# A change to a kernel

A Trainium2 kernel in raw Bass. Each change is traced through the code before it is run; then its result is given, and at the end why.

## The inputs

From the reference program:

~~~python
D_MODEL = 1024
BATCH = 1
SEQ = 256
DEPTH = 2
N_A_LAYERS = DEPTH // 2
N_B_LAYERS = DEPTH - N_A_LAYERS
A_HEADS = 8
A_DK = 128
A_DV = 128
A_KEY_W = A_HEADS * A_DK
A_VAL_W = A_HEADS * A_DV
A_CONV_CH = 2 * A_KEY_W + A_VAL_W
A_IN_W = A_CONV_CH + A_VAL_W + 2 * A_HEADS
CONV_W = 4
CHUNK = 64
B_HEADS = 8
B_DH = 128
B_W = B_HEADS * B_DH
MOBA_BLOCK = 256
MOBA_TOPK = 3
Q_SUB = 32
N_BUCKETS = 32
MAX_DIST = 2048
EPS = 1e-6
N_MIXERS = 2
RET_HEADS = 4
RET_QK_DIM = D_MODEL // RET_HEADS
RET_V_DIM = 2 * D_MODEL // RET_HEADS
RET_QK_WIDTH = RET_HEADS * RET_QK_DIM
RET_WIDTH = RET_HEADS * RET_V_DIM
ROPE_BASE = 10000.0
ATT_HEADS = 16
ATT_HEAD_DIM = 2 * D_MODEL // ATT_HEADS
ATT_WIDTH = ATT_HEADS * ATT_HEAD_DIM
LEFT_CHUNKS = 8
BAND = (LEFT_CHUNKS + 1) * CHUNK
MAX_REL = 2 * CHUNK
N_RET_LAYERS = (DEPTH + 1) // 2
N_ATT_LAYERS = DEPTH // 2
_drawn_inputs = setup_inputs
def setup_inputs(seed=0):
    out = dict(first_inputs(seed))
    for name, value in second_inputs(seed + 1).items():
        if name != "x":
            out[name + "_2"] = value
    return out
def setup_inputs(seed=0):
    import zlib
    import numpy as np
    out = dict(_drawn_inputs(seed))
    spreads = {}
    factors = {'a_norm_g': 4.999,
     'a_out_norm_g': 8.0,
     'kv_norm_g': 8.0,
     'b_norm_g': 8.0,
     'rel_bias': 2.736,
     'final_norm_g': 4.723,
     'att_q_g_2': 7.877,
     'att_k_g_2': 7.725}
    for name, (base, spread) in spreads.items():
        noise = np.random.default_rng([zlib.crc32(name.encode()), seed]).standard_normal(out[name].shape)
        drawn = base * np.exp(spread * noise) if base else spread * noise
        out[name] = jnp.asarray(drawn.astype(out[name].dtype))
    for name, factor in factors.items():
        out[name] = (out[name] * factor).astype(out[name].dtype)
    return out
~~~

## The kernel

This version passes the check below. Parts that the changes do not touch are left out, as marked.

~~~python
import numpy as np
import concourse.bass as bass
from concourse import mybir
from contextlib import ExitStack
P = 128
S = 256
D = 1024
KT = D // P
HEADS = 8
DH = 128
EPS = 1e-6
F32 = mybir.dt.float32
F32R = mybir.dt.float32r
I32 = mybir.dt.int32
U8 = mybir.dt.uint8
ALU = mybir.AluOpType
ACT = mybir.ActivationFunctionType
AX = mybir.AxisListType
NEG = -1e30
COLS = {}
_at = 0
for _name, _n in (("a_norm", 8), ("kv_norm", 8), ("b_norm", 8), ("final_norm", 8), ("norm2", 16), ("ret_gn", 16),
# ... lines 23 to 26 left out
N_COLS = _at
C_IDENT, C_CAUSAL, C_STRICT, C_ONEHOT, N_CONST = 0, 128, 256, 384, 640
LEVELS = 7
N_CHUNKS = 112
RAW = 3
UNITS = 4
ADA_UNITS = 48
JOB_OUT_A, JOB_B, JOB_OUT_B, JOB_C, JOB_OUT_C, JOB_D, JOB_OUT_D, N_JOBS = 16, 20, 36, 40, 64, 68, 100, 104
def chunks_of(job):
    if job < JOB_OUT_C:
        return [job]
    if job < JOB_D:
        return [JOB_OUT_C + 2 * (job - JOB_OUT_C) + h for h in range(2)]
    if job < JOB_OUT_D:
        return [job + 4]
    return [JOB_OUT_D + 4 + 2 * (job - JOB_OUT_D) + h for h in range(2)]
def two_blocks(nc, x_in, wts, ada_w, cols_in, const_in, lmask_in, w_ab, rel_b, rel_d, dtab, pos, out,
               scr_b, scr_d):
    ctx = ExitStack()
    with ctx:
        def sb(name, shape, dt=F32):
            return ctx.enter_context(nc.sbuf_tensor(name, shape, dt))
        def sem(name):
            return ctx.enter_context(nc.semaphore(name))
# ... lines 51 to 53 left out
        hhi = sb("hhi", [P, KT, S], F32R)
        hlo = sb("hlo", [P, KT, S], F32R)
# ... lines 56 to 71 left out
        def col(name, k=0):
            return cols[:, COLS[name] + k:COLS[name] + k + 1]
        def A(at, *shape, parts=P):
            n = int(np.prod(shape))
            v = ar[0:parts, at:at + n]
            if len(shape) == 2:
                v = v.rearrange("p (a b) -> p a b", a=shape[0])
            if len(shape) == 3:
                v = v.rearrange("p (a b c) -> p a b c", a=shape[0], b=shape[1])
            return v
# ... lines 82 to 104 left out
        bias_at = 0
# ... lines 106 to 126 left out
        ps = [ctx.enter_context(nc.psum_tensor(f"ps{i}", [P, 512], F32)) for i in range(8)]
        pj = [ps[0], ps[1]]
        ssb = ps[2]
        def v2(b, w=S):
            return b[:, :].rearrange("p (a b) -> p a b", b=w)
        def group_banks(g):
            return (ps[0], ps[1], ps[7], ps[2]) if g % 2 else (ps[3], ps[4], ps[5], ps[6])
# ... lines 134 to 194 left out
        ada_step_sem = sem("ada_step")
        mod_ok_sem = sem("mod_ok")
        sc_ok_sem = sem("sc_ok")
        m_ok_sem = sem("m_ok")
# ... lines 199 to 223 left out
        def _(sp):
            sp.dma_start(x[:, 0:4, :], x_in[:, 0:4, :]).then_inc(x_in_sem, 16)
            sp.dma_start(x[:, 4:8, :], x_in[:, 4:8, :]).then_inc(x_in_sem, 16)
            sp.dma_start(cols[:, :], cols_in).then_inc(cols_in_sem, 16)
            for c in range(N_CHUNKS):
                if c >= RAW:
                    sp.wait_ge(lo_ok_sem, max(2 * (c - RAW) + 2, 0))
                sp.dma_start(raw[:, c % RAW, :, :].rearrange("p a b -> p (a b)"), wts[c]).then_inc(raw_in[c % RAW], 16)
                if c == 0:
                    sp.dma_start(cst[:, :], const_in).then_inc(const_in_sem, 16)
                    sp.dma_start(A(6144, 8, 16), w_ab).then_inc(ab_in_sem, 16)
                    sp.dma_start(mask_in, lmask_in).then_inc(lmask_in_sem, 16)
                    sp.dma_start(A(8192, 8, parts=32), rel_b).then_inc(rel_in_sem, 16)
                for u in range(ADA_UNITS):
                    if c == (JOB_B + 1 + 3 * u // 4 if u < 24 else JOB_C + 1 + (u - 24)):
                        if u < 2:
                            sp.wait_ge(o_split_sem, 4)
                        else:
                            sp.wait_ge(ada_mul_sem, u - 1)
                        sp.dma_start(ring[:, u % 2, :, :].rearrange("p a b -> p (a b)"), ada_w[u]).then_inc(ada_in[u % 2], 16)
                if c == JOB_C:
                    sp.wait_ge(t_soft_sem, 8)
                    sp.dma_start(posi[:, :], pos.partition_broadcast(P)).then_inc(pos_in_sem, 16)
                    sp.dma_start(dmat[:, :, :], dtab).then_inc(dtab_in_sem, 16)
            for b in range(2):
                sp.wait_ge(bank_free[b], N_JOBS // 2)
            sp.dma_start(out, x[:, :, :]).then_inc(out_ok_sem, 16)
            sp.wait_ge(out_ok_sem, 16)
        @block.gpsimd
        def _(pool):
            pool.memset(ones[:, :], 1.0).then_inc(ones_ok_sem, 1)
            pool.memset(epsc[:, 0:1], EPS).then_inc(ones_ok_sem, 1)
            pool.memset(epsc[:, 1:2], 1.0).then_inc(ones_ok_sem, 1)
            pool.memset(pre[:, :, 0:3], 0.0).then_inc(ones_ok_sem, 1)
            pool.memset(fb[0:8, 256:512], NEG).then_inc(ones_ok_sem, 1)
            pool.memset(rt16[:, 3, :], 1.0).then_inc(ones_ok_sem, 1)
            pool.wait_ge(lmask_in_sem, 16)
            for lv in range(LEVELS):
                pool.tensor_copy(lmask[:, lv, :].rearrange("p (a b) -> p a b", a=4),
                                 mask_in[:, 64 * lv:64 * lv + 64].unsqueeze(1).to_broadcast([P, 4, 64])).then_inc(mask_ok_sem, 1)
            pool.wait_ge(const_in_sem, 16)
            pool.wait_ge(conv_ok_sem, 24)
            pool.tensor_copy(tt[:, :, :], ident.unsqueeze(1).to_broadcast([P, 16, P])).then_inc(tt_ok_sem, 1)
            def ada_unit(u):
                b = ring[:, u % 2, :, :]
                pool.wait_ge(ada_in[u % 2], 16 * (u // 2 + 1))
                pool.tensor_tensor(b, b, sil[:, :].unsqueeze(2).to_broadcast([P, KT, P]), ALU.mult).then_inc(ada_step_sem, 1)
                pool.wait_ge(ada_step_sem, 3 * u + 1)
                pool.tensor_tensor(b[:, 0:4, :], b[:, 0:4, :], b[:, 4:8, :], ALU.add).then_inc(ada_step_sem, 1)
                pool.wait_ge(ada_step_sem, 3 * u + 2)
                pool.tensor_tensor(b[:, 0:2, :], b[:, 0:2, :], b[:, 2:4, :], ALU.add).then_inc(ada_step_sem, 1)
                pool.wait_ge(ada_step_sem, 3 * u + 3)
                if u >= 6:
                    pool.wait_ge(ada_used_sem, u - 5)
                pool.tensor_tensor(ada_sum[:, u % 6, :], b[:, 0, :], b[:, 1, :], ALU.add).then_inc(ada_mul_sem, 1)
            pool.wait_ge(bias_sb_sem, 1)
            pool.dma_start(scr_b.rearrange("p h t -> h p t"), fb[0:8, :].unsqueeze(1).to_broadcast([8, P, 512])).then_inc(scr_out_sem, 16)
            pool.wait_ge(scr_out_sem, 16)
            pool.wait_ge(o_split_sem, 4)
            bias_b = A(bias_at, 8, 384)
            pool.dma_start(bias_b[:, :, 0:256], bass.AP(scr_b.tensor, 127, [[8 * 512 - 1, P], [512, 8], [1, 256]])).then_inc(bias_ok_sem, 16)
            pool.dma_start(bias_b[:, :, 256:384], bass.AP(scr_b.tensor, 255, [[8 * 512 - 1, P], [512, 8], [1, 128]])).then_inc(bias_ok_sem, 16)
            pool.wait_ge(sil_ok_sem, 1)
            for u in range(24):
                ada_unit(u)
            pool.wait_ge(bias_sb_sem, 1)
            pool.dma_start(fb[:, 127:384], rel_d).then_inc(rel_d_in_sem, 16)
            pool.wait_ge(rel_d_in_sem, 16)
            pool.tensor_scalar(fb[:, 0:127], fb[:, 127:254], 0.0, fb[:, 127:128], ALU.mult, ALU.add).then_inc(boot_sem, 1)
            pool.tensor_scalar(fb[:, 384:512], fb[:, 255:383], 0.0, fb[:, 383:384], ALU.mult, ALU.add).then_inc(boot_sem, 1)
            pool.wait_ge(boot_sem, 2)
            pool.dma_start(scr_d.rearrange("p h t -> h p t"), fb[:, :].unsqueeze(1).to_broadcast([16, P, 512])).then_inc(scr_out_sem, 16)
            pool.wait_ge(scr_out_sem, 32)
            for u in range(24, ADA_UNITS):
                ada_unit(u)
            pool.wait_ge(o_split_sem, 12)
            bias_d = A(bias_at, 16, 384)
            for h0 in range(0, 16, 8):
                pool.dma_start(bias_d[:, h0:h0 + 8, 0:256], bass.AP(scr_d.tensor, 127 + 512 * h0, [[16 * 512 - 1, P], [512, 8], [1, 256]])).then_inc(bias_ok_sem, 16)
                pool.dma_start(bias_d[:, h0:h0 + 8, 256:384], bass.AP(scr_d.tensor, 255 + 512 * h0, [[16 * 512 - 1, P], [512, 8], [1, 128]])).then_inc(bias_ok_sem, 16)
            pool.wait_ge(bias_ok_sem, 32 + 64)
            pool.memset(bias_d[0:64, :, 192:256], NEG).then_inc(boot_sem, 1)
            pool.memset(bias_d[0:64, :, 320:384], NEG).then_inc(boot_sem, 1)
        @block.tensor
        def _(pe):
            own_ss = [0]
            def mm(o, l, r, start, stop, skip=True):
                return pe.matmul(o, l, r, start=start, stop=stop, skip_group_check=skip)
            def job(J, form, hi, lo, ready=None):
                bank = v2(pj[J % 2])
                pe.wait_ge(bank_free[J % 2], J // 2)
                cs = chunks_of(J)
                for n, c in enumerate(cs):
                    for half in range(2):
                        unit = 2 * c + half
                        pe.wait_ge(lo_ok_sem, unit + 1)
                        for kk in range(4):
                            k = 4 * half + kk
                            kx = 8 * n + k
                            if ready is not None and k % 2 == 0 and n == 0:
                                pe.wait_ge(h_ok_sem, ready + k // 2 + 1)
                            for t in range(2):
                                w = slice(t * P, t * P + P)
                                for a, (ws, hs) in enumerate(((whi, hi), (whi, lo), (wlo, hi))):
                                    first = n == 0 and k == 0 and t == 0 and a == 0
                                    last = n == len(cs) - 1 and k == KT - 1 and a == 2
                                    if form == "T":
                                        m = mm(bank[:, t, :], ws[:, unit % UNITS, kk, w], hs[:, kx, :], first, last)
                                    else:
                                        m = mm(bank[:, t, :], hs[:, kx, w], ws[:, unit % UNITS, kk, :], first, last)
                        m.then_inc(w_units_sem, 1)
            def sums(src, n, width, cnt_sem, cnt):
                pe.wait_ge(ss_read_sem, own_ss[0])
                for t in range(n):
                    if cnt_sem is not None:
                        pe.wait_ge(cnt_sem, cnt(t))
                    m = mm(ssb[:, 0:width], ones[:, :], src(t), t == 0, t == n - 1)
                m.then_inc(ss_ok_sem, 1)
                own_ss[0] += 1
            def ada(n):
                pe.wait_ge(mod_ok_sem, n)
                for u in range(6 * n, 6 * n + 6):
                    pe.wait_ge(ada_mul_sem, u + 1)
                    mm(ps[7][:, u % 6:u % 6 + 1], ada_sum[:, u % 6, :], ones[:, 0:1], True, True).then_inc(ada_used_sem, 1)
            pe.wait_ge(ones_ok_sem, 6)
            sums(lambda t: xsq_a[:, t, :], 8, S, sq_ok_sem, lambda t: t // 2 + 1)
            pe.wait_ge(const_in_sem, 16)
            def turn_values(i):
                pe.wait_ge(vsil_ok_sem, i + 1)
                pe.wait_ge(vb_ok_sem, i)
                for n in range(4):
                    m = pe.transpose(ps[3][:, n * P:n * P + P], vsil[:, n // 2, (n % 2) * P:(n % 2) * P + P], ident)
                m.then_inc(vT_ok_sem, 1)
            def key_sums(i):
                sums(lambda t: sq_a[:, 2:4, :], 1, 512, qk_sq_sem, lambda t: 2 * i + 2)
            for i in range(4):
                job(3 * i, "T", hhi, hlo, ready=0 if i == 0 else None)
                if i:
                    key_sums(i - 1)
# ... lines 363 to 368 left out
                if i:
                    turn_values(i - 1)
                job(3 * i + 1, "T", hhi, hlo)
                if i == 0:
                    pe.wait_ge(ab_in_sem, 16)
# ... lines 374 to 376 left out
                    pe.wait_ge(rel_in_sem, 16)
                    mm(ps[4][0:8, 0:S], A(8192, 8, parts=32), onehot, True, True).then_inc(bias_ps_sem, 1)
                job(3 * i + 2, "T", hhi, hlo)
                sums(lambda t: sq_a[:, 0:2, :], 1, 512, qk_sq_sem, lambda t: 2 * i + 1)
            job(12, "T", hhi, hlo)
            key_sums(3)
            turn_values(3)
            z_step = [0]
            def z_part():
# ... lines 386 to 393 left out
                for t in range(2):
                    for a, (ws, hs) in enumerate(((whi, hhi), (whi, hlo), (wlo, hhi))):
                        m = mm(v2(pj[J % 2])[:, t, :], ws[:, unit % UNITS, kk, t * P:t * P + P], hs[:, k, :],
                               k == 0 and t == 0 and a == 0, k == KT - 1 and a == 2)
# ... lines 398 to 400 left out
            def keys_turned(c, b0, b1):
                for h in range(8):
                    m = pe.transpose((b0 if h < 4 else b1)[:, (h % 4) * P:(h % 4) * P + P], kh[:, h, c * P:c * P + P], ident)
                m.then_inc(kT_ok_sem, 1)
# ... lines 405 to 431 left out
            for lv in range(LEVELS):
                n = 1 << lv
                for g in range(4):
# ... lines 435 to 437 left out
                    for m4 in range(4):
                        blk = 4 * g + m4
                        T = tt[:, blk, :].rearrange("p (a two b) -> p a two b", two=2, b=n)[:, :, 0, :]
# ... lines 441 to 462 left out
            for g in range(2):
                for n in range(4):
                    h = 4 * g + n
                    m = mm(ps[2 + g][:, n * P:n * P + P], uu[:, h, :], vb[:, h, :], True, True)
                m.then_inc(un_ok_sem, 1)
            for g in range(2):
                for n in range(4):
                    h = 4 * g + n
                    m = mm(ps[4 + g][:, n * P:n * P + P], kbe[:, h, :], uu[:, 8 + h, :], True, True)
                m.then_inc(wt_ok_sem, 1)
            for g in range(2):
                pe.wait_ge(vn_ok_sem, g + 1)
                for n in range(4):
                    h = 4 * g + n
                    m = mm(ps[6 + g][:, n * P:n * P + P], kdec[:, h, :], vn0[:, h, :], True, True)
                m.then_inc(st_ok_sem, 1)
            for g in range(2):
                pe.wait_ge(stv_sem, g + 1)
                pe.wait_ge(wv_sem, g + 1)
                for n in range(4):
                    h = 4 * g + n
                    mm(ps[2 + g][:, n * P:n * P + P], uu[:, 8 + h, :], vb[:, 8 + h, :], n == 0, False)
                    m = mm(ps[2 + g][:, n * P:n * P + P], wt_[:, h, :], st1[:, h, :], False, n == 3)
                m.then_inc(vn1_ok_sem, 1)
            pe.wait_ge(egb_sem, 2)
            for i in range(4):
# ... lines 489 to 491 left out
                for n in range(2):
                    h = 2 * i + n
                    mm(b[:, n * S:n * S + P], vn0[:, h, :], qkd[:, h, :], n == 0, False)
                    mm(b[:, n * S + P:n * S + S], st1[:, h, :], qh[:, h, P:S], False, False)
                    m = mm(b[:, n * S + P:n * S + S], vn1[:, h, :], qkd[:, 8 + h, :], False, n == 1)
                m.then_inc(o_ok_sem, 1)
                sums(lambda t: osq[:, 2 * (i % 2):2 * (i % 2) + 2, :], 1, 512, o_sq_sem, lambda t: i + 1)
            pe.wait_ge(o_split_sem, 4)
            for J in range(JOB_OUT_A, JOB_B):
                job(J, "T", ohi, olo)
            def x_sums(n):
                sums(lambda t: xsq[:, t, :], 8, S, sq_ok_sem, lambda t: 4 * n + t // 2 + 1)
            def attend(J0, pairs, soft0, o0, h_q, h_kv, normed, ready, extra):
                def turn(i):
                    pe.wait_ge(p_soft_sem, soft0 + i + 1)
                    for hh in range(2):
                        pe.wait_ge(pT_v_sem, 2 * (soft0 + i) + hh)
                        for a, c0 in enumerate((256, 0, 128)):
                            m = pe.transpose(ps[5][:, a * P:a * P + P], ts[:, hh, c0:c0 + P], ident)
                        m.then_inc(pT_ok_sem, 1)
                def mix(i):
                    pe.wait_ge(pT_v_sem, 2 * (soft0 + i) + 2)
                    Jv = J0 + 4 * i + 3
                    pe.wait_ge(bank_free[Jv % 2], Jv // 2 + 1)
                    pe.wait_ge(o_split_sem, o0 + i)
                    for hh in range(2):
                        mm(ps[6][:, hh * S:hh * S + S], vs[:, 0, hh * P:hh * P + P], pt[:, hh, 0:256], hh == 0, False)
                        m = mm(ps[6][:, hh * S + P:hh * S + S], vs[:, 1, hh * P:hh * P + P], pt[:, hh, 256:384], False, hh == 1)
                    m.then_inc(o_ok_sem, 1)
                for i in range(pairs):
                    J = J0 + 4 * i
                    job(J, "T", *h_q, ready=ready[0] if i == 0 else None)
                    job(J + 1, "T", *h_kv, ready=ready[1] if i == 0 else None)
                    if i:
                        turn(i - 1)
                    extra(i, 0)
                    if normed:
                        sums(lambda t: sqb[:, 0:2, :], 1, 512, qk_sq_sem, lambda t: 8 + 2 * i + 1)
                    job(J + 2, "T", *h_q)
                    if i:
                        mix(i - 1)
                    extra(i, 1)
                    if normed:
                        sums(lambda t: sqb[:, 2:4, :], 1, 512, qk_sq_sem, lambda t: 8 + 2 * i + 2)
                    job(J + 3, "S", *h_kv)
                    if normed:
                        pe.wait_ge(qk_ok_sem, 8 + 2 * i + 2)
                    else:
                        for b in range(2):
                            pe.wait_ge(bank_free[b], J // 2 + 1)
                    pe.wait_ge(t_soft_sem, 2 * (soft0 + i))
                    for hh in range(2):
                        mm(ps[3 + hh][:, 0:256], qn[:, hh, P:S], kn[:, hh, :], True, False)
                        m = mm(ps[3 + hh][:, 256:384], qn[:, hh, 0:P], kn[:, hh, 0:P], False, True)
                        m.then_inc(s_ok_sem, 1)
                turn(pairs - 1)
                mix(pairs - 1)
            x_sums(1)
            def ada_b(i, part):
                if part and i:
                    ada(i - 1)
            attend(JOB_B, 4, 0, 4, (ohi[:, 8:16, :], olo[:, 8:16, :]), (hhi, hlo), False, (4, 8), ada_b)
            pe.wait_ge(o_split_sem, 8)
            for J in range(JOB_OUT_B, JOB_C):
                job(J, "T", ohi, olo)
            x_sums(2)
            ada(3)
            x_sums(3)
            def mix_c(h):
                for Jv in (JOB_C + 6 * h + 4, JOB_C + 6 * h + 5):
                    pe.wait_ge(bank_free[Jv % 2], Jv // 2 + 1)
                pe.wait_ge(sd_ok_sem, h + 1)
                pe.wait_ge(o_split_sem, 8 + h)
                for t in range(4):
                    b = ps[3 + t // 2]
                    c0 = (t % 2) * S
                    mm(b[:, c0:c0 + S], vs[:, 0, t * P:t * P + P], sd[:, 0:256], t % 2 == 0, False)
                    m = mm(b[:, c0 + P:c0 + S], vs[:, 1, t * P:t * P + P], sd[:, 256:384], False, t % 2 == 1)
                m.then_inc(o_ok_sem, 1)
            def sums_c(h):
                sums(lambda t: sq4[:, t, :], 4, S, o_sq_sem, lambda t: 4 + h + 1)
            for h in range(4):
                J = JOB_C + 6 * h
                job(J, "T", hhi, hlo, ready=12 if h == 0 else None)
                if h:
                    mix_c(h - 1)
                job(J + 1, "T", hhi, hlo)
                job(J + 2, "T", hhi, hlo)
                if h:
                    sums_c(h - 1)
                    ada(3 + h)
                pe.wait_ge(rope_ok_sem, 2 * h + 2)
                pe.wait_ge(sd_ok_sem, h)
                for kt in range(2):
                    mm(ps[5][:, 0:256], kn[:, kt, 0:P], qn[:, kt, :], kt == 0, False)
                    m = mm(ps[5][:, 256:384], kn[:, kt, P:S], qn[:, kt, P:S], False, kt == 1)
                m.then_inc(sc_ok_sem, 1)
                job(J + 3, "T", hhi, hlo)
                job(J + 4, "S", hhi, hlo)
                job(J + 5, "S", hhi, hlo)
            mix_c(3)
            sums_c(3)
            ada(7)
            pe.wait_ge(o_split_sem, 12)
            for J in range(JOB_OUT_C, JOB_D):
                job(J, "T", ohi, olo)
            x_sums(4)
            attend(JOB_D, 8, 4, 12, (hhi, hlo), (hhi, hlo), True, (16, 16), lambda i, p: None)
            pe.wait_ge(o_split_sem, 20)
            for J in range(JOB_OUT_D, N_JOBS):
                job(J, "T", ohi, olo)
        @block.scalar
        def _(act):
            ss_n = [0]
            def ln_exp_set():
                act.add_instruction(mybir.InstLoadActFuncSet(name=nc.get_next_instruction_name(), act_func_set_id=6, ins=[], outs=[]))
            def high(c):
                if c >= N_CHUNKS:
                    return
                for half in range(2):
                    unit = 2 * c + half
                    act.wait_ge(raw_in[c % RAW], 16 * (c // RAW + 1))
                    act.wait_ge(w_units_sem, max(unit + 1 - UNITS, 0))
                    act.wait_ge(lo_ok_sem, max(unit + 1 - UNITS, 0))
                    act.activation(whi[:, unit % UNITS, :, :], raw[:, c % RAW, 4 * half:4 * half + 4, :], ACT.Copy).then_inc(hi_ok_sem, 1)
            def at_job(J):
                for c in chunks_of(J):
                    high(c + 1)
                act.wait_ge(w_units_sem, 2 * chunks_of(J)[-1] + 2)
            def bank(J):
                return v2(pj[J % 2])
            def bank_taken(e, J):
                e.wait_ge(bank_free[J % 2], J // 2 + 1)
            def rsqrt(dst, width, scale):
                ss_n[0] += 1
                act.wait_ge(ss_ok_sem, ss_n[0])
                act.activation(dst, ssb[:, 0:width] if len(dst.shape) == 2 else v2(ssb), ACT.Ln, scale=scale, bias=epsc[:, 0:1]).then_inc(ss_read_sem, 1)
                act.wait_ge(ss_read_sem, ss_n[0])
                act.activation(dst, dst, ACT.Exp, scale=-0.5).then_inc(rs_ok_sem, 1)
            def split_h(prep, src, dst):
                for t in range(4):
                    act.wait_ge(hf_ok_sem, 8 * prep + 2 * t + 2)
                    act.activation(dst[:, 2 * t:2 * t + 2, :], src[:, 2 * t:2 * t + 2, :], ACT.Copy).then_inc(hh_ok_sem, 1)
            def square_x(J0):
                for n in range(4):
                    J = J0 + n
                    for c in chunks_of(J):
                        high(c + 1)
                    bank_taken(act, J)
                    act.activation(xsq[:, 2 * n:2 * n + 2, :], x[:, 2 * n:2 * n + 2, :], ACT.Square).then_inc(sq_ok_sem, 1)
# ... lines 642 to 647 left out
            high(0)
            split_h(0, hf_a, hhi)
            act.wait_ge(cols_in_sem, 16)
            act.activation(sil[:, :], cols[:, COLS["cond"]:COLS["cond"] + KT], ACT.Silu).then_inc(sil_ok_sem, 1)
            for i in range(4):
                for k in range(3):
                    J = 3 * i + k
                    at_job(J)
                    act.wait_ge(conv_ok_sem, max(6 * (i - 1) + 2 * k + 2, 0))
                    act.activation(pre[:, 2 * k:2 * k + 2, 3:259], bank(J), ACT.Copy).then_inc(bank_free[J % 2], 1)
                    if k == 0 and i:
                        rsqrt(rs_a[:, 2:4, :], 512, 1.0)
                    if k:
# ... lines 661 to 695 left out
            def gate_z(J):
                i = J - 12
                act.wait_ge(w_units_sem, 2 * J + 2)
                act.activation(zt[:, 2 * i:2 * i + 2, :], bank(J), ACT.Silu).then_inc(bank_free[J % 2], 1)
# ... lines 700 to 727 left out
            def attend(J0, pairs, soft0, v0, normed):
                def soft(i):
                    si = soft0 + i
                    for hh in range(2):
                        act.wait_ge(m_ok_sem, 2 * si + hh + 1)
                        for a, (c0, c1) in enumerate(((0, 256), (256, 384))):
                            k = 2 * hh + a
                            m = act.activation(ts[:, hh, c0:c1], ts[:, hh, c0:c1], ACT.Exp, bias=sm[:, 0, k:k + 1], accum_out=sm[:, 1, k:k + 1])
                        m.then_inc(e_soft_sem, 1)
                def turned(i):
                    for hh in range(2):
                        act.wait_ge(pT_ok_sem, 2 * (soft0 + i) + hh + 1)
                        act.activation(pt[:, hh, :], ps[5][:, 0:384], ACT.Copy).then_inc(pT_v_sem, 1)
                def split_c(J):
                    for c in chunks_of(J):
                        high(c + 1)
                for i in range(pairs):
                    J = J0 + 4 * i
                    split_c(J)
                    if i:
                        if normed:
                            ln_exp_set()
                        soft(i - 1)
                    for k, (raw_, to) in enumerate(((qraw, qn), (kraw, kn))):
                        if k:
                            split_c(J + 1)
                        act.wait_ge(w_units_sem, 2 * chunks_of(J + k)[-1] + 2)
                        if normed:
                            act.activation(sqb[:, 2 * k:2 * k + 2, :], bank(J + k), ACT.Square).then_inc(qk_sq_sem, 1)
                            act.wait_ge(qk_ok_sem, max(8 + 2 * (i - 1) + k + 1, 0))
                            act.activation(raw_[:, :, :], bank(J + k), ACT.Copy).then_inc(bank_free[(J + k) % 2], 1)
                        else:
                            act.wait_ge(s_ok_sem, 2 * (soft0 + i))
                            act.activation(to[:, :, :], bank(J + k), ACT.Copy).then_inc(bank_free[(J + k) % 2], 1)
                    if i:
                        turned(i - 1)
                    if normed:
                        if i == 0:
                            ln_exp_set()
                        rsqrt(rsb[:, 0:2, :], 512, 1.0 / DH)
                    split_c(J + 2)
                    split_c(J + 3)
                    if normed:
                        rsqrt(rsb[:, 2:4, :], 512, 1.0 / DH)
                    act.wait_ge(w_units_sem, 2 * chunks_of(J + 2)[-1] + 2)
                    act.activation(zs[:, 2 * (i % 2):2 * (i % 2) + 2, :], bank(J + 2), ACT.Silu).then_inc(bank_free[J % 2], 1)
                    act.wait_ge(w_units_sem, 2 * chunks_of(J + 3)[-1] + 2)
                    act.wait_ge(o_ok_sem, v0 + i)
                    act.activation(vs[:, :, 0:256], bank(J + 3), ACT.Copy).then_inc(bank_free[(J + 3) % 2], 1)
                ln_exp_set()
                soft(pairs - 1)
                turned(pairs - 1)
# ... lines 780 to 795 left out
            for h in range(5):
                J = JOB_C + 6 * h
# ... lines 798 to 829 left out
        def _(dve):
            steps = [0]
            def own(ins):
                steps[0] += 1
                ins.then_inc(dve_own_sem, 1)
            rs_n = [0]
            def low(c):
                if c >= N_CHUNKS:
                    return
                for half in range(2):
                    unit = 2 * c + half
                    dve.wait_ge(hi_ok_sem, unit + 1)
                    dve.tensor_tensor(wlo[:, unit % UNITS, :, :], raw[:, c % RAW, 4 * half:4 * half + 4, :],
                                      whi[:, unit % UNITS, :, :].bitcast(F32), ALU.subtract).then_inc(lo_ok_sem, 1)
            def lows(J):
                for c in chunks_of(J):
                    low(c + 1)
            def sums_done(J):
                dve.wait_ge(w_units_sem, 2 * chunks_of(J)[-1] + 2)
            def bank(J):
                return v2(pj[J % 2])
            def next_rs():
                rs_n[0] += 1
                dve.wait_ge(rs_ok_sem, rs_n[0])
            def wide(v, n):
                return v.unsqueeze(1).to_broadcast([P, n, v.shape[-1]])
            def prepare(prep, gain, shift, f, rs, hi, lo):
                def lo_part(p):
                    dve.wait_ge(hh_ok_sem, 4 * prep + p + 1)
                    r = slice(2 * p, 2 * p + 2)
                    dve.tensor_tensor(lo[:, r, :], f[:, r, :], hi[:, r, :].bitcast(F32), ALU.subtract).then_inc(h_ok_sem, 1)
                dve.wait_ge(h_ok_sem, 4 * prep)
                for t in range(KT):
                    m = dve.scalar_tensor_tensor(out=f[:, t, :], in0=x[:, t, :], scalar=gain(t), in1=rs, op0=ALU.mult, op1=ALU.mult)
                    if shift is not None:
                        own(m)
                        dve.wait_ge(dve_own_sem, steps[0])
                        m = dve.tensor_scalar(f[:, t, :], f[:, t, :], shift(t), None, ALU.add)
                    m.then_inc(hf_ok_sem, 1)
                    if t >= 3 and t % 2:
                        lo_part(t // 2 - 1)
                lo_part(3)
            def split_o(src, tile, n):
                dve.wait_ge(dve_own_sem, steps[0])
                r = slice(tile, tile + n)
                own(dve.tensor_copy(ohi[:, r, :], src))
                dve.wait_ge(dve_own_sem, steps[0])
                return dve.tensor_tensor(olo[:, r, :], src, ohi[:, r, :].bitcast(F32), ALU.subtract)
# ... lines 878 to 881 left out
            def conv(i, k, dst):
                dve.wait_ge(qk_ok_sem, max(2 * i - 1 if k == 0 else 2 * i, 0))
                for t in range(2):
                    tile = 8 * k + 2 * i + t
                    u = pre[:, 2 * k + t, :]
                    own(dve.tensor_scalar(dst[:, t, :], u[:, 3:259], col("conv", 4 * tile + 3), None, ALU.mult))
                    for j in (2, 1, 0):
                        dve.wait_ge(dve_own_sem, steps[0])
                        m = dve.scalar_tensor_tensor(out=dst[:, t, :], in0=u[:, j:j + S], scalar=col("conv", 4 * tile + j), in1=dst[:, t, :], op0=ALU.mult, op1=ALU.add)
                        if j:
                            own(m)
                    m.then_inc(conv_ok_sem, 1)
            def take_mod(i):
                dve.wait_ge(ada_used_sem, 6 * i + 6)
                a0 = COLS["ada_b"] + 6 * i
                dve.tensor_tensor(mod[:, 6 * i:6 * i + 6], ps[7][:, 0:6], cols[:, a0:a0 + 6], ALU.add).then_inc(mod_ok_sem, 1)
            def take_values(i):
                dve.wait_ge(vT_ok_sem, i + 1)
                for n in range(4):
                    h, c = 2 * i + n // 2, n % 2
                    m = dve.tensor_scalar(vb[:, 8 * c + h, :], ps[3][:, n * P:n * P + P], hc[:, 1, 8 * c + h:8 * c + h + 1], None, ALU.mult)
                m.then_inc(vb_ok_sem, 1)
            def l2_normalised(i, n):
                to, sc = ((qh, DH ** -0.5), (kh, 1.0))[n]
                next_rs()
                dve.scalar_tensor_tensor(out=to[:, 2 * i:2 * i + 2, :], in0=raw_a[:, 2 * n:2 * n + 2, :], scalar=sc, in1=rs_a[:, 2 * n:2 * n + 2, :], op0=ALU.mult, op1=ALU.mult).then_inc(qk_ok_sem, 1)
            dve.wait_ge(ones_ok_sem, 6)
            for i in range(4):
                for k in range(3):
                    J = 3 * i + k
# ... lines 912 to 949 left out
            def keys_by_position(c, to, w, b0, b1):
                dve.wait_ge(kT_ok_sem, 2 - c)
                for h in range(8):
                    m = dve.tensor_scalar(to[:, h, :], (b0 if h < 4 else b1)[:, (h % 4) * P:(h % 4) * P + P], w[:, h:h + 1], None, ALU.mult)
                m.then_inc(kcol_ok_sem, 1)
# ... lines 955 to 987 left out
            for lv in range(LEVELS):
# ... lines 989 to 991 left out
                for g in range(4):
                    dve.wait_ge(tp_ok_sem, 4 * lv + g + 1)
                    T = tt[:, 4 * g:4 * g + 4, :].rearrange("p g c -> p (g c)").rearrange("p (a two b) -> p a two b", two=2, b=n)[:, :, 0, :]
# ... lines 995 to 1006 left out
            def add_x(J0, gate=None):
                for n in range(4):
                    J = J0 + n
                    lows(J)
                    sums_done(J)
                    if gate is None:
                        dve.tensor_tensor(x[:, 2 * n:2 * n + 2, :], bank(J), x[:, 2 * n:2 * n + 2, :], ALU.add).then_inc(bank_free[J % 2], 1)
                    else:
                        for t in range(2):
                            k = 2 * n + t
                            m = dve.scalar_tensor_tensor(out=x[:, k, :], in0=bank(J)[:, t, :], scalar=mod[:, gate + k:gate + k + 1], in1=x[:, k, :], op0=ALU.mult, op1=ALU.add)
                        m.then_inc(bank_free[J % 2], 1)
            def attend(J0, pairs, soft0, bias, normed, modded):
                def scores_in(i):
                    si = soft0 + i
                    for hh in range(2):
                        dve.wait_ge(s_ok_sem, 2 * si + hh + 1)
                        dve.wait_ge(pT_ok_sem, max(2 * si + hh - 1, 0))
                        own_ts = dve.scalar_tensor_tensor(out=ts[:, hh, :], in0=ps[3 + hh][:, 0:384], scalar=DH ** -0.5, in1=bias[:, 2 * i + hh, :], op0=ALU.mult, op1=ALU.add)
                        own_ts.then_inc(t_soft_sem, 1)
                        dve.wait_ge(t_soft_sem, 2 * si + hh + 1)
                        for a, (c0, c1) in enumerate(((0, 256), (256, 384))):
                            m = dve.tensor_reduce(sm[:, 0, 2 * hh + a:2 * hh + a + 1], ts[:, hh, c0:c1], AX.X, ALU.max, negate=True)
                        m.then_inc(m_ok_sem, 1)
                def scale_p(i):
                    for hh in range(2):
                        dve.wait_ge(e_soft_sem, 2 * (soft0 + i) + hh + 1)
                        dve.wait_ge(p_soft_sem, soft0 + i)
                        own(dve.reciprocal(sm[:, 2, 2 * hh:2 * hh + 2], sm[:, 1, 2 * hh:2 * hh + 2]))
                        dve.wait_ge(dve_own_sem, steps[0])
                        for a, (c0, c1) in enumerate(((0, 256), (256, 384))):
                            m = dve.tensor_scalar(ts[:, hh, c0:c1], ts[:, hh, c0:c1], sm[:, 2, 2 * hh + a:2 * hh + a + 1], None, ALU.mult)
                    m.then_inc(p_soft_sem, 1)
                def finish(i):
                    dve.wait_ge(o_ok_sem, soft_o + i + 1)
                    dve.wait_ge(o_split_sem, soft_o + i)
                    dve.wait_ge(bank_free[J0 % 2], (J0 + 4 * i + 2) // 2 + 1)
                    own(dve.tensor_tensor(of[:, :, :], v2(ps[6]), zs[:, 2 * (i % 2):2 * (i % 2) + 2, :], ALU.mult))
                    split_o(of[:, :, :], 2 * i, 2).then_inc(o_split_sem, 1)
                soft_o = 4 if not normed else 12
                for i in range(pairs):
                    J = J0 + 4 * i
                    lows(J)
                    if i:
                        scores_in(i - 1)
                        scale_p(i - 1)
                    lows(J + 1)
                    lows(J + 2)
                    if normed:
                        next_rs()
                        dve.wait_ge(s_ok_sem, 2 * (soft0 + i))
                        dve.scalar_tensor_tensor(out=qn[:, :, :], in0=qraw[:, :, :], scalar=col("att_q"), in1=rsb[:, 0:2, :], op0=ALU.mult, op1=ALU.mult).then_inc(qk_ok_sem, 1)
                    lows(J + 3)
                    if normed:
                        next_rs()
                        dve.scalar_tensor_tensor(out=kn[:, :, :], in0=kraw[:, :, :], scalar=col("att_k"), in1=rsb[:, 2:4, :], op0=ALU.mult, op1=ALU.mult).then_inc(qk_ok_sem, 1)
                    if i:
                        finish(i - 1)
                    if modded and i:
                        take_mod(i - 1)
                scores_in(pairs - 1)
                scale_p(pairs - 1)
                finish(pairs - 1)
            add_x(JOB_OUT_A)
            next_rs()
            prepare(1, lambda t: col("b_norm", t), None, hf, rsb[:, 0, :], ohi[:, 8:16, :], olo[:, 8:16, :])
            prepare(2, lambda t: col("kv_norm", t), None, hf, rsb[:, 0, :], hhi, hlo)
            dve.wait_ge(bias_ok_sem, 32)
            attend(JOB_B, 4, 0, A(bias_at, 8, 384), False, True)
            add_x(JOB_OUT_B)
            next_rs()
            for t in range(KT):
                m = dve.scalar_tensor_tensor(out=x[:, t, :], in0=x[:, t, :], scalar=col("final_norm", t), in1=rsb[:, 0, :], op0=ALU.mult, op1=ALU.mult)
                if t % 2:
                    m.then_inc(xn_ok_sem, 1)
            take_mod(3)
            dve.wait_ge(mod_ok_sem, 4)
            def scaled_gain(l):
                own(dve.scalar_tensor_tensor(out=gsc[:, 8 * l:8 * l + 8], in0=mod[:, 24 * l + 8:24 * l + 16], scalar=1.0, in1=cols[:, COLS["norm2"] + 8 * l:COLS["norm2"] + 8 * l + 8], op0=ALU.add, op1=ALU.mult))
            scaled_gain(0)
            dve.wait_ge(dve_own_sem, steps[0])
            dve.wait_ge(pos_in_sem, 16)
            own(dve.tensor_copy(ang, posi))
            dve.wait_ge(dve_own_sem, steps[0])
            own(dve.tensor_scalar(ang, ang, col("inv_freq"), None, ALU.mult))
            dve.wait_ge(dve_own_sem, steps[0])
            own(dve.tensor_scalar(tr1, ang, float(1.0 / (2 * np.pi)), 12582912.0, ALU.mult, ALU.add))
            dve.wait_ge(dve_own_sem, steps[0])
            own(dve.tensor_scalar(tr1, tr1, 12582912.0, None, ALU.subtract))
            two_pi = 2 * np.pi
            c1 = 6.28125
# ... lines 1098 to 1104 left out
            own(dve.tensor_scalar(tr1, ang, lim, -lim, ALU.min, ALU.max))
            own(dve.tensor_scalar(ang, ang, float(np.pi / 2), None, ALU.add))
            dve.wait_ge(dve_own_sem, steps[0])
            own(dve.tensor_scalar(tr2, ang, float(np.pi), -two_pi, ALU.is_gt, ALU.mult))
# ... lines 1109 to 1112 left out
            next_rs()
            prepare(3, lambda t: gsc[:, t:t + 1], lambda t: mod[:, t:t + 1], hf, rsb[:, 0, :], hhi, hlo)
            dve.wait_ge(fin_rope_sem, 2)
            dve.wait_ge(dtab_in_sem, 16)
            def finish_c(h):
                next_rs()
                dve.wait_ge(o_split_sem, 8 + h)
                for b in range(2):
                    if b:
                        dve.wait_ge(dve_own_sem, steps[0])
                    own(dve.tensor_tensor(of[:, :, :], v2(ps[3 + b]), wide(rsb[:, 0, :], 2), ALU.mult))
                    dve.wait_ge(dve_own_sem, steps[0])
                    for t in range(2):
                        k = 2 * b + t
                        own(dve.scalar_tensor_tensor(out=of[:, t, :], in0=of[:, t, :], scalar=col("ret_gn", 4 * h + k), in1=zs_c[:, 4 * (h % 2) + k, :], op0=ALU.mult, op1=ALU.mult))
                    m = split_o(of[:, :, :], 4 * h + 2 * b, 2)
                    if b == 0:
                        own(m)
                m.then_inc(o_split_sem, 1)
            for h in range(4):
                J = JOB_C + 6 * h
# ... lines 1134 to 1143 left out
                    dve.tensor_tensor(to[:, 1, :], rt2[:, 0, :], rt1[:, 1, :], ALU.add).then_inc(rope_ok_sem, 1)
                lows(J + 2)
                lows(J + 3)
                dve.wait_ge(sc_ok_sem, h + 1)
                dve.wait_ge(o_ok_sem, 8 + h)
                dve.tensor_tensor(sd, ps[5][:, 0:384], dmat[:, h, :], ALU.mult).then_inc(sd_ok_sem, 1)
                lows(J + 4)
                if h:
                    finish_c(h - 1)
                    take_mod(3 + h)
                lows(J + 5)
            finish_c(3)
            take_mod(7)
            dve.wait_ge(mod_ok_sem, 8)
            add_x(JOB_OUT_C, gate=16)
            scaled_gain(1)
            dve.wait_ge(dve_own_sem, steps[0])
            next_rs()
            prepare(4, lambda t: gsc[:, 8 + t:9 + t], lambda t: mod[:, 24 + t:25 + t], hf, rsb[:, 0, :], hhi, hlo)
            dve.wait_ge(bias_ok_sem, 96)
            dve.wait_ge(boot_sem, 4)
            attend(JOB_D, 8, 4, A(bias_at, 16, 384), True, False)
            add_x(JOB_OUT_D, gate=40)
def shape_tables():
    import math
    cst = np.zeros((P, N_CONST), np.float32)
    cst[:, C_IDENT:C_IDENT + P] = np.eye(P)
    j, i = np.arange(P)[:, None], np.arange(P)[None, :]
    cst[:, C_CAUSAL:C_CAUSAL + P] = np.where(i >= j, 0, NEG)
    cst[:, C_STRICT:C_STRICT + P] = np.where(i > j, -1, 0)
    n = np.arange(S)
    nf = np.maximum(n, 1).astype(np.float32)
    large = 16 + (np.log(nf / np.float32(16)) / np.float32(math.log(2048 / 16)) * np.float32(16)).astype(np.int32)
    bucket = np.where(n < 16, n, np.minimum(large, 31))
    for t in range(S):
        cst[bucket[S - 1 - t], C_ONEHOT + t] = 1
    lmask = np.zeros((P, LEVELS, 64), np.int32)
    for lv in range(LEVELS):
        w = 1 << lv
        left = [c for c in range(P) if (c // w) % 2 == 0]
        for k, c in enumerate(left):
            lmask[c // (2 * w) * 2 * w + w:c // (2 * w) * 2 * w + 2 * w, lv, k] = 1
    dtab = np.zeros((P, 4, 384), np.float32)
    lg = np.log(1.0 - 2.0 ** (-5.0 - np.arange(4, dtype=np.float64)))
    jj, ii = np.arange(S)[:, None], np.arange(S)[None, :]
    for h in range(4):
        full = np.where(jj // 64 <= ii // 64, np.exp(lg[h] * np.abs(ii - jj)), 0) / 16
        dtab[:, h, 0:256] = full[0:P]
        dtab[:, h, 256:384] = full[P:, P:]
    inv = (1.0 / (np.float32(10000.0) ** (np.arange(0, 256, 2, dtype=np.float32) / np.float32(256)))).astype(np.float32)
    return cst, lmask.reshape(P, LEVELS * 64), dtab, inv
def laid_out(z):
    def split(w, rows0, cols0):
        return w[rows0:rows0 + D, cols0:cols0 + 256].reshape(KT, P, 256).transpose(1, 0, 2).reshape(P, KT * 256)
# ... lines 1198 to 1224 left out
    for n in range(4):
        for hf in range(2):
            chunks.append(split(z["att_w_out_2"][0], D * hf, 256 * n))
    ada = []
    for l in range(2):
        for u in range(24):
            ada.append(z["ada_w_2"][l][:, 128 * u:128 * u + 128].reshape(KT, P, 128).transpose(1, 0, 2).reshape(P, KT * 128))
    def down(v):
        return v.reshape(-1, P).T
# ... lines 1234 to 1238 left out
    cols = np.concatenate([down(z["a_norm_g"][0]), down(z["kv_norm_g"]), down(z["b_norm_g"][0]), down(z["final_norm_g"]),
                           down(z["norm_g_2"].reshape(-1)), down(z["ret_gn_g_2"][0]), down(z["att_q_g_2"][0]),
                           down(z["att_k_g_2"][0]), down(z["a_out_norm_g"][0]), conv, down(z["c_2"][0]),
                           down(z["ada_b_2"].reshape(-1)), rows, inv[:, None]], axis=1)
    return {
        "x_t": z["x"][0].T.reshape(KT, P, S).transpose(1, 0, 2),
        "weights": np.stack(chunks),
        "ada": np.stack(ada),
        "cols": cols,
        "consts": cst,
# ... lines 1249 to 1255 left out
def kernel(**inputs):
# ... lines 1257 to 1261 left out
    aps = [nc.dram_tensor(k, v.shape, mybir.dt.from_np(v.dtype), kind="ExternalInput").ap() for k, v in arrays.items()]
    out = nc.dram_tensor("out_t", (P, KT, S), F32, kind="ExternalOutput").ap()
    scr_b = nc.dram_tensor("bias_rows_b", (P, 8, 512), F32, kind="Internal").ap()
    scr_d = nc.dram_tensor("bias_rows_d", (P, 16, 512), F32, kind="Internal").ap()
# ... lines 1266 to 1271 left out
~~~

## The check

Each version is built for the chip and then run in the instruction-level simulator with its race detector on. The run must end, and the outputs must be finite and agree with the reference within bounds. A version can fail by a data race, a semaphore race, a deadlock, NaN or inf, wrong values, a read of memory that it has not written, or a refusal by the build. The simulator fills memory that was never written with NaN and refuses most reads of bytes that still belong to an earlier tile.

## Change 1, to the kernel above

~~~diff
--- before.py
+++ after.py
@@ -235,7 +235,7 @@
                     sp.dma_start(mask_in, lmask_in).then_inc(lmask_in_sem, 16)
                     sp.dma_start(A(8192, 8, parts=32), rel_b).then_inc(rel_in_sem, 16)
                 for u in range(ADA_UNITS):
-                    if c == (JOB_B + 1 + 3 * u // 4 if u < 24 else JOB_C + 1 + (u - 24)):
+                    if c == (JOB_B + 1 + u if u < 18 else JOB_C + (u - 18) if u < 42 else 76 + 2 * (u - 42)):
                         if u < 2:
                             sp.wait_ge(o_split_sem, 4)
                         else:
@@ -284,7 +284,7 @@
             pool.dma_start(bias_b[:, :, 0:256], bass.AP(scr_b.tensor, 127, [[8 * 512 - 1, P], [512, 8], [1, 256]])).then_inc(bias_ok_sem, 16)
             pool.dma_start(bias_b[:, :, 256:384], bass.AP(scr_b.tensor, 255, [[8 * 512 - 1, P], [512, 8], [1, 128]])).then_inc(bias_ok_sem, 16)
             pool.wait_ge(sil_ok_sem, 1)
-            for u in range(24):
+            for u in range(18):
                 ada_unit(u)
             pool.wait_ge(bias_sb_sem, 1)
             pool.dma_start(fb[:, 127:384], rel_d).then_inc(rel_d_in_sem, 16)
@@ -294,7 +294,7 @@
             pool.wait_ge(boot_sem, 2)
             pool.dma_start(scr_d.rearrange("p h t -> h p t"), fb[:, :].unsqueeze(1).to_broadcast([16, P, 512])).then_inc(scr_out_sem, 16)
             pool.wait_ge(scr_out_sem, 32)
-            for u in range(24, ADA_UNITS):
+            for u in range(18, 42):
                 ada_unit(u)
             pool.wait_ge(o_split_sem, 12)
             bias_d = A(bias_at, 16, 384)
@@ -304,6 +304,8 @@
             pool.wait_ge(bias_ok_sem, 32 + 64)
             pool.memset(bias_d[0:64, :, 192:256], NEG).then_inc(boot_sem, 1)
             pool.memset(bias_d[0:64, :, 320:384], NEG).then_inc(boot_sem, 1)
+            for u in range(42, ADA_UNITS):
+                ada_unit(u)
         @block.tensor
         def _(pe):
             own_ss = [0]
@@ -548,14 +550,14 @@
                 mix(pairs - 1)
             x_sums(1)
             def ada_b(i, part):
-                if part and i:
+                if part and i in (1, 2):
                     ada(i - 1)
             attend(JOB_B, 4, 0, 4, (ohi[:, 8:16, :], olo[:, 8:16, :]), (hhi, hlo), False, (4, 8), ada_b)
             pe.wait_ge(o_split_sem, 8)
             for J in range(JOB_OUT_B, JOB_C):
                 job(J, "T", ohi, olo)
             x_sums(2)
-            ada(3)
+            ada(2)
             x_sums(3)
             def mix_c(h):
                 for Jv in (JOB_C + 6 * h + 4, JOB_C + 6 * h + 5):
@@ -575,11 +577,11 @@
                 job(J, "T", hhi, hlo, ready=12 if h == 0 else None)
                 if h:
                     mix_c(h - 1)
+                    ada(2 + h)
                 job(J + 1, "T", hhi, hlo)
                 job(J + 2, "T", hhi, hlo)
                 if h:
                     sums_c(h - 1)
-                    ada(3 + h)
                 pe.wait_ge(rope_ok_sem, 2 * h + 2)
                 pe.wait_ge(sd_ok_sem, h)
                 for kt in range(2):
@@ -591,12 +593,15 @@
                 job(J + 5, "S", hhi, hlo)
             mix_c(3)
             sums_c(3)
-            ada(7)
+            ada(6)
             pe.wait_ge(o_split_sem, 12)
             for J in range(JOB_OUT_C, JOB_D):
                 job(J, "T", ohi, olo)
             x_sums(4)
-            attend(JOB_D, 8, 4, 12, (hhi, hlo), (hhi, hlo), True, (16, 16), lambda i, p: None)
+            def ada_d(i, part):
+                if part and i == 6:
+                    ada(7)
+            attend(JOB_D, 8, 4, 12, (hhi, hlo), (hhi, hlo), True, (16, 16), ada_d)
             pe.wait_ge(o_split_sem, 20)
             for J in range(JOB_OUT_D, N_JOBS):
                 job(J, "T", ohi, olo)
@@ -1062,8 +1067,8 @@
                         dve.scalar_tensor_tensor(out=kn[:, :, :], in0=kraw[:, :, :], scalar=col("att_k"), in1=rsb[:, 2:4, :], op0=ALU.mult, op1=ALU.mult).then_inc(qk_ok_sem, 1)
                     if i:
                         finish(i - 1)
-                    if modded and i:
-                        take_mod(i - 1)
+                    if i in modded:
+                        take_mod(modded[i])
                 scores_in(pairs - 1)
                 scale_p(pairs - 1)
                 finish(pairs - 1)
@@ -1072,15 +1077,15 @@
             prepare(1, lambda t: col("b_norm", t), None, hf, rsb[:, 0, :], ohi[:, 8:16, :], olo[:, 8:16, :])
             prepare(2, lambda t: col("kv_norm", t), None, hf, rsb[:, 0, :], hhi, hlo)
             dve.wait_ge(bias_ok_sem, 32)
-            attend(JOB_B, 4, 0, A(bias_at, 8, 384), False, True)
+            attend(JOB_B, 4, 0, A(bias_at, 8, 384), False, {2: 0, 3: 1})
             add_x(JOB_OUT_B)
             next_rs()
             for t in range(KT):
                 m = dve.scalar_tensor_tensor(out=x[:, t, :], in0=x[:, t, :], scalar=col("final_norm", t), in1=rsb[:, 0, :], op0=ALU.mult, op1=ALU.mult)
                 if t % 2:
                     m.then_inc(xn_ok_sem, 1)
-            take_mod(3)
-            dve.wait_ge(mod_ok_sem, 4)
+            take_mod(2)
+            dve.wait_ge(mod_ok_sem, 3)
             def scaled_gain(l):
                 own(dve.scalar_tensor_tensor(out=gsc[:, 8 * l:8 * l + 8], in0=mod[:, 24 * l + 8:24 * l + 16], scalar=1.0, in1=cols[:, COLS["norm2"] + 8 * l:COLS["norm2"] + 8 * l + 8], op0=ALU.add, op1=ALU.mult))
             scaled_gain(0)
@@ -1150,11 +1155,11 @@
                 lows(J + 4)
                 if h:
                     finish_c(h - 1)
-                    take_mod(3 + h)
+                    take_mod(2 + h)
                 lows(J + 5)
             finish_c(3)
-            take_mod(7)
-            dve.wait_ge(mod_ok_sem, 8)
+            take_mod(6)
+            dve.wait_ge(mod_ok_sem, 7)
             add_x(JOB_OUT_C, gate=16)
             scaled_gain(1)
             dve.wait_ge(dve_own_sem, steps[0])
@@ -1162,7 +1167,8 @@
             prepare(4, lambda t: gsc[:, 8 + t:9 + t], lambda t: mod[:, 24 + t:25 + t], hf, rsb[:, 0, :], hhi, hlo)
             dve.wait_ge(bias_ok_sem, 96)
             dve.wait_ge(boot_sem, 4)
-            attend(JOB_D, 8, 4, A(bias_at, 16, 384), True, False)
+            attend(JOB_D, 8, 4, A(bias_at, 16, 384), True, {6: 7})
+            dve.wait_ge(mod_ok_sem, 8)
             add_x(JOB_OUT_D, gate=40)
 def shape_tables():
     import math
~~~

### Trace

1. Hunks in order.
 - SP: chunks at which `ada_w[u]` loads into `ring[:, u % 2]`; touches `ada_in`, `ada_mul_sem`.
 - Pool: units split 18 / 24 / 6, the last six after the `bias_d` memsets; touches `ring`, `ada_sum`, `fb`, `scr_d`.
 - PE `ada_b`: `ada(0)`, `ada(1)` at i=1, 2. After `x_sums(2)`: `ada(2)`. Loop C: `ada(2 + h)` moves before job J+1. Then `ada(6)`, and `ada(7)` in D at i=6. All use `ps[7]`, `ada_used_sem`, `mod_ok_sem`.
 - DVE: `modded` becomes a dict; takes 0, 1 in B; 2; 3..5 in C; 6; 7 in D; waits on `mod_ok_sem` become 3, 7 and 8.

2. SP numbers. u=0..17 gives c=21..38; u=18..41 gives c=40..63; u=42..47 gives c=76, 78, .. 86. Each u matches exactly one c below 112, so all 48 load in rising order. A slot rewrite waits `ada_mul_sem >= u - 1`, meaning unit u-2, the slot's last user, has made its final read. Pool waits `16 * (u // 2 + 1)`; u=42 gives 352 on slot 0, its 22nd load. The counts agree.

3. Module order. PE runs `ada` 0..7 once each, and DVE takes 0..7 once each. `ada(n)` waits `mod_ok_sem >= n`; take n waits `ada_used_sem >= 6n + 6`. So in `ps[7]` the PE writes and DVE reads alternate strictly, which rules out a bank conflict there. `ada_sum` slot u%6 is rewritten after `ada_used_sem >= u - 5`, the use of unit u-6. Closed.

4. Does `ada(1)` at B i=2 deadlock now that take 0 moves to DVE i=2? J=28. PE has done jobs 28..30, `turn(1)` and `mix(1)`, and waits for `mod_ok_sem` 1. DVE must pass `lows(31)`, that is low(32), then `finish(1)`. High(32) needs `w_units_sem` 61 and 62; job 30 brings 62. Raw chunk 32 needs `lo_ok_sem` 60, given by low(29) in `lows(28)`. ACT reaches `split_c(31)` before waiting for job 31, and `turned(1)` needs only `turn(1)`. `finish(1)` needs `mix(1)` and the free of job 26's bank. Take 0 then needs `ada_used_sem` 6, given at i=1. No cycle.

5. Are units 6..11 available there? Unit 11 loads at c=32, after `ada_mul_sem >= 10` (unit 9, which needs used 4). Pool can build up to unit 11 on used 6. For `ada(0)` at i=1, after job 26, unit 5 loads at c=26. Fine. SP's first dependence on `ada(1)` is u=14 at c=35 (ada_mul 13, so unit 12, so used 7); raw 35 is already issued and step 4 needs nothing past 32.

6. B to C. `ada(2)` follows jobs 36..39 and `x_sums(2)`; units 12..17 load at c=33..38, and unit 17 needs used 12. Take 1 at DVE i=3 gives `mod_ok_sem` 2. At c=40, u=18 waits ada_mul 17 (unit 16, used 11), before the `t_soft_sem` wait; both are met without C. At c=42, u=20 needs unit 18, used 13, hence `ada(2)`. Raw 42 is already out, and jobs 36..39 with lookahead need chunk 40 only. Pool's `fb` and `scr_d` work lies between units 17 and 18 and waits only on `bias_sb_sem` 1, which it has already waited for, on its own DMAs and on `boot_sem` 2.

7. `fb` may now be rewritten one pair earlier. Its printed reader, the `scr_b` DMA, is closed by `scr_out_sem` 16 beforehand. `scr_d` goes out before the later wait for 32. No clash shows.

8. Loop C. For n=2+h, units 6n..6n+5 load at c=6n+22..6n+27, and `ada(n)` follows job J=6n+28. First trip n=3: c=40..45, job 46. SP's stall on this call is u=26 at c=48; raw 48 is out, raw 49 is held. Could `mix_c(0)` need chunk 49? High(49) needs `w_units_sem` 95, which is job 47, later on the PE. So nothing before `mix_c(0)` can depend on it. The same distance holds at n=4 (c=54, job 52) and n=5 (c=60, job 58). `mod_ok_sem` 4 and 5 come from DVE at h=1, 2, before their `lows(J + 5)`, hence before the next first job. The ACT lines of this loop are left out, but the `w_units_sem` argument does not need them.

9. `ada(6)`: units 36..41, loaded c=58..63; unit 41 needs used 36, given by `ada(5)`. Take 5 in h=3 gives `mod_ok_sem` 6. Take 6 gives 7, matching the changed wait.

10. Are `mod` columns ready at each read? `scaled_gain(0)` reads 8:16 and prepare 3 reads 0:8; takes 0..2 cover 0:18, behind `mod_ok_sem` 3. `add_x(JOB_OUT_C, gate=16)` reads 16:24, takes 2, 3. `scaled_gain(1)` reads 32:40 and prepare 4 reads 24:32; takes 4..6 end at 42. `gate=40` reads 40:48, takes 6 and 7, behind `mod_ok_sem` 8. Every column has a writer, and take 7 writes 42:48, which nothing else reads earlier.

11. Phase D. Pool issues the `bias_d` DMAs, waits 96, and does both memsets (`boot_sem` 4) before units 42..47. Loads for u=42, 43 wait on units 40, 41; u=44 at c=80 waits on unit 42, needing used 37, already 42. Unit 47 needs used 42. Pool does not depend on D's progress except through the loads. `ada(7)` at i=6 follows job 94, chunk 98, past c=86. DVE takes it after `finish(5)`; `mod_ok_sem` 7 was long since given. No cycle.

12. Does `ps[7]` collide in D? `attend` uses `ps[3]`..`ps[6]`, `ssb` is `ps[2]`, and `pj` is banks 0 and 1. Bank 7 is free. `matmul(..., True, True)` on single columns restarts the bank's written bits, and no group accumulates there.

13. Do `ring`, `ada_sum` or `sil` now share bytes with something live in D? Their allocation is in left-out lines. Against `bias_d` there is some evidence: in the passing code Pool's `o_split_sem` 12 came from `finish_c(3)`, before `take_mod(7)`, so nothing printed tied the ring reads of unit 47's last add (`b[:, 0, :]` and `b[:, 1, :]`) to the `bias_d` DMA; an overlap with those bytes would have left DMA writes unordered against Pool reads, since issue order is no completion order. For `qraw`, `kraw` and `sqb` no printed line decides, so no fault can be charged.

14. Legality: Pool touches SBUF only, and no operand has a new shape. `i in modded` receives a dict in both calls; `extra` gets a two-argument `ada_d`. Nothing printed would be refused.

15. Weighing: the counts close in every phase. The riskiest access is the ring load at c=76..86 beside attention D. Its reuse order closes on `sp.wait_ge(ada_mul_sem, u - 1)`, its result on `dve.wait_ge(mod_ok_sem, 8)`; the unseen layout is the residual doubt. The forecast is a pass.

Verdict before the run: it passes the check (chance of passing: 81 in 100).

### Result

The version passed the check.

## Why change 1 passed

A near version deadlocked:

~~~text
DeadlockException: Deadlock detected!
simulate(): machine quiescent with 29 timeline(s) still parked — deadlock:
  core 0 I-10575: parked on SemWait { wait: SyncWait { sync_type: semaphore, id: 111, ant_name: Some("hi_ok"), wait_mode: sem_ge_imm, wait_value: Some(99), wait_reg: None }, receive_overhead_ns: 7 }
  core 0 I-210: parked on SemWait { wait: SyncWait { sync_type: semaphore, id: 160, ant_name: Some("ada_mul"), wait_mode: sem_ge_imm, wait_value: Some(25), wait_reg: None }, receive_overhead_ns: 0 }
[cut]
~~~

From that version to this one:

~~~diff
--- before.py
+++ after.py
@@ -578,9 +578,9 @@
                 if h:
                     mix_c(h - 1)
+                    ada(2 + h)
                 job(J + 1, "T", hhi, hlo)
                 job(J + 2, "T", hhi, hlo)
                 if h:
                     sums_c(h - 1)
-                    ada(2 + h)
                 pe.wait_ge(rope_ok_sem, 2 * h + 2)
                 pe.wait_ge(sd_ok_sem, h)
~~~

The tightest place is the module product in loop C. At h=1, `ada(2 + h)` is `ada(3)`. SP at c=48 issues raw chunk 48, then for u=26 waits `ada_mul_sem` 25, which is unit 24. Pool's unit 24 waits `ada_used_sem` 19, the first matmul of `ada(3)`. Raw chunk 49 is held until then.

Here `ada(2 + h)` stands right after `mix_c(h - 1)`, behind job 46 only. `high(49)` waits `w_units_sem` 95, which job 47 gives, so nothing before that point can need chunk 49. The rule comes from the code: the call must precede any PE wait that depends on the held chunk.

The near version placed the call after jobs 47 and 48 and `sums_c(0)`. Its message shows both ends: `ada_mul` 25 is SP's u=26, and `hi_ok` 99 is DVE's `low(49)` (unit 98). `ada_used_sem` had not reached 19, so PE had not reached `ada(3)`. PE was likely held at `sums_c(0)` or job 48, behind ScalarE work placed after `high(49)`. Those ScalarE lines are left out and the message is cut.

The original kernel had the late position too, but there u=32 came at c=49, so chunk 49 was issued before the stall and only chunk 50 was held.

On a chip. No chip run of this version is shown, and a pass in the simulator leaves that open.

The trace in hindsight. Step 8 decided it: it found u=26 at c=48 and raw 49 held, and closed on `w_units_sem` 95 from job 47, the distance the near version lost.

Step 7 is false in "`fb` may now be rewritten one pair earlier". Unit 17 now loads at c=38, and unit 23 loaded at c=38 before (21 + 69 // 4). The old gate, `ada_used_sem` 18, fell in the same pair. Its closing on `scr_out_sem` 16 stands.

Step 13 rested on left-out allocations and an inference from the passing code; the pass settles that doubt for the simulator only. Step 8 rightly avoided the unseen ScalarE lines.

To carry over. When a prefetch schedule is moved in a kernel whose one load queue also feeds the main chunks, find the chunk held behind each stalled wait. Then check that the instruction which frees the wait comes before anything on its engine that needs that chunk.
